# A change to a kernel

A Trainium2 kernel in Tile for eight cores. Each change is traced through the code before it is run; then its result is given, and at the end why.

## The inputs

From the reference program:

~~~python
D_MODEL = 2048
BATCH = 1
SEQ = 256
DEPTH = 2
CHUNK = 64
N_MIXERS = 4
EPS = 1e-6
N_MOD = 6
CONV_WIDTH = 31
GLA_HEADS = 4
GLA_DK = D_MODEL // (2 * GLA_HEADS)
GLA_DV = D_MODEL // GLA_HEADS
GLA_GATE_RANK = 16
GLA_GATE_TEMP = 16.0
RET_HEADS = 8
RET_DK = D_MODEL // RET_HEADS
RET_DV = 2 * RET_DK
ROPE_BASE = 10000.0
SGU_CHUNK = 128
SGU_HEADS = 8
SGU_WIDTH = 2 * D_MODEL
SGU_HEAD_DIM = SGU_WIDTH // SGU_HEADS
FFN_HIDDEN = 5632
FFN_CONV_WIDTH = 3
GLA_IN = 2 * GLA_HEADS * GLA_DK + 2 * GLA_HEADS * GLA_DV + GLA_GATE_RANK
RET_IN = 2 * RET_HEADS * RET_DK + 2 * RET_HEADS * RET_DV
kernel_name = 'hybrid_streaming_encoder_interleaved'
_drawn_inputs = setup_float32
def setup_float32(seed: int = 0) -> dict:
    key = jax.random.key(0)
    ks = iter(jax.random.split(key, 32))
    f32 = jnp.float32
    def nrm(shape, scale):
        return jax.random.normal(next(ks), shape, f32) * scale
    D, F = D_MODEL, FFN_HIDDEN
    nA, nB, nC, nD = (_n_uses(m) for m in range(N_MIXERS))
    return {
        'x': nrm((BATCH, SEQ, D), 1.0),
        'c': nrm((BATCH, D), 1.0),
        'ada_w': nrm((DEPTH, D, N_MOD * D), 0.5 * D ** -0.5),
        'ada_b': nrm((DEPTH, N_MOD * D), 0.02),
        'norm_g': 1.0 + nrm((DEPTH, 4, D), 0.05),
        'ffn_w_in': nrm((DEPTH, D, 2 * F), D ** -0.5),
        'ffn_conv_w': nrm((DEPTH, FFN_CONV_WIDTH, F), FFN_CONV_WIDTH ** -0.5),
        'ffn_conv_b': nrm((DEPTH, F), 0.02),
        'ffn_w_out': nrm((DEPTH, F, D), F ** -0.5),
        'cm_w_in': nrm((nA, D, 2 * D), D ** -0.5),
        'cm_dw_w': nrm((nA, CONV_WIDTH, D), CONV_WIDTH ** -0.5),
        'cm_dw_b': nrm((nA, D), 0.02),
        'cm_ln_g': 1.0 + nrm((nA, D), 0.05),
        'cm_ln_b': nrm((nA, D), 0.05),
        'cm_w_out': nrm((nA, D, D), D ** -0.5),
        'gla_w_in': nrm((nB, D, GLA_IN), D ** -0.5),
        'gla_w_gate': nrm((nB, GLA_GATE_RANK, GLA_HEADS * GLA_DK), GLA_GATE_RANK ** -0.5),
        'gla_b_gate': nrm((nB, GLA_HEADS * GLA_DK), 0.1),
        'gla_norm_g': 1.0 + nrm((nB, GLA_DV), 0.05),
        'gla_w_out': nrm((nB, GLA_HEADS * GLA_DV, D), (GLA_HEADS * GLA_DV) ** -0.5),
        'ret_w_in': nrm((nC, D, RET_IN), D ** -0.5),
        'ret_w_out': nrm((nC, RET_HEADS * RET_DV, D), (RET_HEADS * RET_DV) ** -0.5),
        'sgu_w_in': nrm((nD, D, 2 * SGU_WIDTH), D ** -0.5),
        'sgu_ln_g': 1.0 + nrm((nD, SGU_WIDTH), 0.05),
        'sgu_ln_b': nrm((nD, SGU_WIDTH), 0.05),
        'sgu_w_s': nrm((nD, SGU_HEADS, SGU_CHUNK, SGU_CHUNK), SGU_CHUNK ** -0.5),
        'sgu_b_s': 1.0 + nrm((nD, SGU_HEADS, SGU_CHUNK), 0.1),
        'sgu_w_out': nrm((nD, SGU_WIDTH, D), SGU_WIDTH ** -0.5),
    }
def setup_float32(seed=0):
    import zlib
    import numpy as np
    out = dict(_drawn_inputs(seed))
    spreads = {}
    factors = {'ffn_conv_b': 7.492,
     'cm_dw_b': 3.849,
     'cm_ln_g': 2.767,
     'cm_ln_b': 2.882,
     'gla_b_gate': 4.272,
     'gla_norm_g': 4.15}
    for name, (base, spread) in spreads.items():
        noise = np.random.default_rng([zlib.crc32(name.encode()), seed]).standard_normal(out[name].shape)
        drawn = base * np.exp(spread * noise) if base else spread * noise
        out[name] = __import__('jax').numpy.asarray(drawn.astype(out[name].dtype))
    for name, factor in factors.items():
        out[name] = (out[name] * factor).astype(out[name].dtype)
    return out
def setup_inputs():
    return {k: jnp.asarray(v).astype(jnp.bfloat16) for k, v in setup_float32(0).items()}
~~~

## The kernel

This version passes the check below. Parts that the changes do not touch are left out, as marked.

~~~python
import heapq
from contextlib import ExitStack
from concourse import mybir
import concourse.bass as bass
from concourse.masks import make_identity
BF = mybir.dt.bfloat16
F32 = mybir.dt.float32
I32 = mybir.dt.int32
U8 = mybir.dt.uint8
ALU = mybir.AluOpType
ACT = mybir.ActivationFunctionType
GROUP = [list(range(8))]
AXES = ("core_a", "core_b", "hbm")
D = 2048
# ... lines 15 to 20 stand in the diff
        "ffn_conv_b": (None, AXES),
        "ffn_w_out": (None, AXES, None),
        "cm_dw_w": (None, None, AXES),
# ... lines 24 to 32 left out
def bcast_mid(ap2, n):
    p, a = ap2.shape
    return ap2.unsqueeze(1).to_broadcast([p, n, a])
def bcast_last(ap2, n):
    p, a = ap2.shape
    return ap2.unsqueeze(2).to_broadcast([p, a, n])
# ... lines 39 to 41 left out
    def __call__(self, out, in_, nbytes, eng=None):
        nc = self.tc.nc
        ins = (eng or nc.sync).dma_start(out=out, in_=in_)
# ... lines 45 to 57 left out
class Event:
    def __init__(self):
        self.t, self.waiters = None, []
class Lock:
    def __init__(self, st, n):
        self.st, self.n, self.q = st, n, []
    def take(self):
        while self.n == 0:
            ev = Event()
            self.q.append(ev)
            yield ev
        self.n -= 1
    def give(self):
        self.n += 1
        if self.q:
            self.st.set(self.q.pop(0))
class Streams:
    def __init__(self):
        self.heap, self.n, self.now = [], 0, 0.0
    def spawn(self, gen, at=None):
        self.n += 1
        heapq.heappush(self.heap, (self.now if at is None else at, self.n, gen))
    def set(self, ev, delay=0.0):
        ev.t = self.now + delay
        for gen, t in ev.waiters:
            self.spawn(gen, max(t, ev.t))
        ev.waiters = []
    def run(self):
        while self.heap:
            self.now, _, gen = heapq.heappop(self.heap)
            now = self.now
# ... lines 89 to 92 left out
            if isinstance(v, Event):
                if v.t is None:
                    v.waiters.append((gen, now))
# ... lines 96 to 99 left out
def kernel(tc, ins, outs):
    E = mybir.EngineType
    with ExitStack() as ctx:
        ctx.enter_context(tc.manual_schedule(engines={E.PE, E.DVE, E.Activation, E.Pool, E.SP}))
        _body(ctx, tc, ins, outs)
MM = 0.068
TILES = [128] * 5 + [64]
def _body(ctx, tc, ins, outs):
    nc = tc.nc
    out = outs[0]
    V, S, T, P = nc.vector, nc.scalar, nc.tensor, nc.gpsimd
# ... lines 111 to 117 stand in the diff
    pmm = ctx.enter_context(tc.psum_pool(name="pmm", bufs=3))
    py = ctx.enter_context(tc.psum_pool(name="py", bufs=3))
    pms = ctx.enter_context(tc.psum_pool(name="pms", bufs=1))
    pmd = ctx.enter_context(tc.psum_pool(name="pmd", bufs=1))
# ... lines 122 to 124 left out
        return py.tile(shape, F32, name="yy", tag="yy")
    def mst(shape):
        return pms.tile(shape, F32, name="ms", tag="ms")
    def mdt(shape):
        return pmd.tile(shape, F32, name="md", tag="md")
    ld = Loader(tc, 1100000)
    st = Streams()
    ms_lock = Lock(st, 1)
    mm_lock = Lock(st, 3)
# ... lines 134 to 139 stand in the diff
    P.dma_start(out=cmrow[0:62, :], in_=ins["cm_dw_w"][0].rearrange("t (c p) -> (t c) p", p=128))
    for i, n in enumerate(("cm_dw_b", "cm_ln_g", "cm_ln_b")):
        P.dma_start(out=cmrow[62 + 2 * i:64 + 2 * i, :], in_=ins[n][0].rearrange("(c p) -> c p", p=128))
# ... lines 143 to 152 stand in the diff
    w_ada = {}
    def load_ada(l, j):
        tiles = []
        for q in range(2):
            t = wk.tile([128, 8, 256], BF, name="wk", tag="wk")
            for u in range(2):
                k = q * 8 + u * 4
                ld(t[:, u * 4:u * 4 + 4, :], ada_v[l][:, k:k + 4, j, bass.ds(pid * 256, 256)], 128 * 1024 * 2)
            tiles.append(t)
# ... lines 162 to 165 left out
        tiles = []
        for q in range(4):
            t = wk.tile([128, 4, 512], BF, name="wk", tag="wk")
# ... lines 169 to 173 left out
        tiles = []
        for q in range((nrows + 127) // 128):
            n = min(128, nrows - q * 128)
            t = wk.tile([128, D], BF, name="wk", tag="wk")
# ... lines 178 to 181 left out
        arrive[key] = ld.t + 2
# ... lines 183 to 185 left out
        tiles = []
# ... lines 187 to 192 left out
    def load_gla_in():
        w = ins["gla_w_in"][0].rearrange("(k p) n -> p k n", p=128)
        tiles = []
        for q in range(8):
            t = wk.tile([128, 2, 4, 256], BF, name="wk", tag="wk")
            for g, off in enumerate((head * 256, head * 256 + 1024, pid * 256 + 2048, pid * 256 + 4096)):
                ld(t[:, :, g, :], w[:, q * 2:(q + 1) * 2, bass.ds(off, 256)], 128 * 512 * 2)
            tiles.append(t)
        arrive["gin"] = ld.t + 2
# ... lines 202 to 207 stand in the diff
    xo = sb.tile([32, D], BF, name="rx", tag="rx")
    for h in range(2):
# ... lines 210 to 217 stand in the diff
    V.memset(ones512[:], 1.0 / 512.0)
    ones8 = cst.tile([8, 128], F32, name="ones8")
# ... lines 220 to 238 stand in the diff
        box.append(transposed(*a))
        ms_lock.give()
    def transposed(rows, nrow, ncol_tiles, name):
        ps = mst([128, ncol_tiles, nrow])
        for i in range(ncol_tiles):
            T.matmul(ps[:, i, :], rows[0:nrow, i * 128:(i + 1) * 128], ident[0:nrow, 0:nrow], start=True, stop=True)
        t = cst.tile([128, ncol_tiles, nrow], F32, name=name)
# ... lines 246 to 284 stand in the diff
    P.dma_start(out=fcrow[6:8, 0:704], in_=ins["ffn_conv_b"][:, :])
    glrow = cst.tile([4, 128], BF, name="glrow")
    P.dma_start(out=glrow[0:2, :], in_=ins["gla_b_gate"][0].rearrange("(c p) -> c p", p=128))
    P.dma_start(out=glrow[2:4, :], in_=ins["gla_norm_g"][0].rearrange("(c p) -> c p", p=128))
# ... lines 289 to 294 stand in the diff
        return modall[:, l * 6 + j, :]
    def mods(pairs):
        n = len(pairs)
        yield from md_lock.take()
        ps = mdt([128, n, 2])
        for a, (l, j) in enumerate(pairs):
            yield max(0.0, arrive["ada", l, j] - st.now)
            w = w_ada[l, j]
            for i in range(2):
                for k in range(NKT):
                    T.matmul(ps[:, a, i:i + 1], w[k // 8][:, k % 8, i * 128:(i + 1) * 128], cT[:, k:k + 1], start=(k == 0), stop=(k == NKT - 1))
                yield 0.45
# ... lines 307 to 313 stand in the diff
            (r,) = cc.sems
            inc = cc.remote_dma_broadcast_einops(every[:], mine[:], remote_sem=r, repeat="R p a i -> S p R a i")
            cc.wait_inc(r, inc, acquire=[every[:]])
        yield 3.0
# ... lines 318 to 327 stand in the diff
        yield 0.4
        for q in pairs:
            st.set(mod_ready.setdefault(q, Event()))
    for _l in range(2):
        for _j in range(6):
            mod_ready[_l, _j] = Event()
    xs = cst.tile([128, 2, NKT, 16], F32, name="xs")
    def own_x():
        yield from mm_lock.take()
        ps = mmt([128, NKT, 32])
# ... lines 338 to 342 left out
    hT = {}
    h_ready = {}
    def out_proj(actT, wts, krows):
# ... lines 346 to 368 left out
        if split < nk:
# ... lines 370 to 372 left out
            st.spawn(evac(0))
            yield part(1, split, nk)
            st.spawn(evac(1))
        else:
            for g in (0, 1):
                yield part(g, 0, nk)
                st.spawn(evac(g))
        for g in (2, 3):
            yield part(g, 0, nk)
# ... lines 382 to 408 stand in the diff
        b = sm.tile([128, 2, 256], BF, name="rb")
# ... lines 410 to 427 stand in the diff
        b = sm.tile([128, 2, 256], BF, name="rb")
# ... lines 429 to 476 stand in the diff
            ps = mmt([16, 4, 128])
            for i in range(4):
                T.matmul(ps[:, i, :], xb[:, g * 4 + i, :], ident[:], start=True, stop=True)
            if g % 2 == 0:
                S.copy(out=orow[:, g * 512:(g + 1) * 512], in_=ps[:].rearrange("p a b -> p (a b)"))
            else:
                V.tensor_copy(orow[:, g * 512:(g + 1) * 512], ps[:].rearrange("p a b -> p (a b)"))
            mm_lock.give()
        yield 1.5
        full = sb.tile([128, D], BF, name="hT", tag="hT")
        with tc.collective(replica_groups=GROUP, stream=h, shared_outs=[full[:]], sems=1) as cc:
            (r,) = cc.sems
            inc = cc.remote_dma_broadcast_einops(full[:], orow[:], remote_sem=r, repeat="R p f -> S (R p) f")
            cc.wait_inc(r, inc, acquire=[full[:]])
        nc.sync.dma_start(out=out[0, h * 128:(h + 1) * 128, :], in_=full[:])
    for l in range(2):
        for stage in ("mix", "ffn"):
            for h in range(2):
                h_ready[l, stage, h] = Event()
    glu = cst.tile([128, 2, 286], BF, name="glu")
    V.memset(glu[:, :, 0:30], 0.0)
    stats = {}
    stats_ready = {0: Event(), 1: Event()}
    def first_h(h):
        t = xnT[h]
# ... lines 502 to 508 stand in the diff
        hT[0, "mix", h] = t
    def cm_in(h):
        yield from mm_lock.take()
        ps = mmt([128, 4, 128])
        for m in (2, 3, 0, 1):
            for k in range(NKT):
                T.matmul(ps[:, m, :], w_cm_in[k // 4][:, k % 4, m * 128:(m + 1) * 128], hT[0, "mix", h][:, :, k, :], start=(k == 0), stop=(k == NKT - 1))
            yield 16 * MM
        th = sm.tile([128, 2, 128], F32, name="th")
        S.activation(out=th[:], in_=ps[:, 2:4, :], func=ACT.Tanh, scale=0.5)
        V.tensor_scalar(out=th[:], in0=th[:], scalar1=0.5, scalar2=0.5, op0=ALU.mult, op1=ALU.add)
        V.tensor_tensor(out=glu[:, :, 30 + h * 128:158 + h * 128], in0=ps[:, 0:2, :], in1=th[:], op=ALU.mult)
        mm_lock.give()
    def cm_conv(h):
        yield from mm_lock.take()
        ps = mmt([128, 2, 128])
        for c in range(2):
            for tap in range(31):
                i = tap * 2 + c
                T.matmul(ps[:, c, :], diags[i // 11][:, i % 11, :], glu[:, c, h * 128 + tap:h * 128 + tap + 128], start=(tap == 0), stop=(tap == 30))
# ... lines 529 to 551 stand in the diff
            inc = cc.remote_dma_broadcast_einops(every[:], mine[:], remote_sem=r, repeat="R p f -> S (R p) f")
            cc.wait_inc(r, inc, acquire=[every[:]])
        yield 3.5
        yield from ms_lock.take()
# ... lines 556 to 577 stand in the diff
    fcp_box = []
    def ffn_in(l, h, w):
        act = sb.tile([128, 6, 128], BF, name="fact")
        x = hT[l, "ffn", h]
        for g in range(3):
            yield from mm_lock.take()
# ... lines 584 to 604 left out
        S.copy(out=ab[0:n, j, 2 + o:130 + o], in_=ps[0:n, i, :])
        S.activation(out=cv[0:n, i, :], in_=ps[0:n, i, :], func=ACT.Identity, scale=fcp[0:n, j, l * 3 + 2:l * 3 + 3], bias=fcp[0:n, j, 6 + l:7 + l])
# ... lines 607 to 610 left out
        S.activation(out=cv[0:n, i, :], in_=cv[0:n, i, :], func=ACT.Silu)
# ... lines 612 to 622 left out
    def gla_consts():
# ... lines 624 to 626 left out
        P.affine_select(out=maskF[:], in_=maskF[:], pattern=[[1, 128]], compare_op=ALU.is_ge, fill=0.0, base=0, channel_multiplier=-1)
        P.memset(maskF[0:64, 64:128], 0.0)
        P.memset(maskB[:], 1.0)
        P.affine_select(out=maskB[:], in_=maskB[:], pattern=[[-1, 128]], compare_op=ALU.is_gt, fill=0.0, base=0, channel_multiplier=1)
# ... lines 631 to 638 left out
        gc["state"] = cst.tile([128, 2, 256], F32, name="state")
    def gate(h, gps, box):
# ... lines 641 to 643 left out
        ms_lock.give()
        yield 0.3
        yield from ms_lock.take()
        lps = mst([128, 2, 128])
# ... lines 648 to 677 stand in the diff
        x = hT[1, "mix", h]
        yield from ms_lock.take()
        gps = mst([16, 128])
        for k in range(NKT):
            T.matmul(gps[:], glow_w[:, k, :], x[:, :, k, :], start=(k == 0), stop=(k == NKT - 1))
        yield 16 * MM
        box = {}
        st.spawn(gate(h, gps, box))
        yield from mm_lock.take()
        pr4 = mmt([128, 4, 128])
        for m in range(4):
            for k in range(NKT):
# ... lines 690 to 696 stand in the diff
        for m in range(4):
            for k in range(NKT):
                T.matmul(pqk[:, m, :], w[k // 2][:, k % 2, m // 2, (m % 2) * 128:(m % 2 + 1) * 128], x[:, :, k, :], start=(k == 0), stop=(k == NKT - 1))
            yield 16 * MM
            if m == 0:
                yield from ms_lock.take()
# ... lines 703 to 726 stand in the diff
        yield from mm_lock.take()
# ... lines 728 to 734 stand in the diff
        pf = mmt([128, 2, 128])
        for c in range(2):
            T.matmul(pf[:, 0, :], kf[:, c, :], qf[:, c, :], start=(c == 0), stop=(c == 1))
        for c in range(2):
            T.matmul(pf[:, 1, :], kb[:, c, :], qb[:, c, :], start=(c == 0), stop=(c == 1))
        V.copy_predicated(sc[:], gc["F"][:], pf[:, 0, :])
        V.copy_predicated(sc[:], gc["B"][:], pf[:, 1, :])
        mm_lock.give()
        state = gc["state"]
        yield 2.0
        yield from mm_lock.take()
        po = mmt([128, 2, 128])
        inter = []
        for n in range(2):
            first = h == 0 and n == 0
            last = h == 1 and n == 1
            if not last:
                pu = yt([128, 2, 256])
# ... lines 753 to 759 stand in the diff
                if first:
                    V.tensor_copy(state[:], pu[:])
                else:
                    for c in range(2):
                        V.scalar_tensor_tensor(out=state[:, c, :], in0=state[:, c, :], scalar=bl[:, c, n:n + 1], in1=pu[:, c, :], op0=ALU.mult, op1=ALU.add)
            yield 0.9
        for m in range(2):
            T.matmul(po[:, m, :], v[:, m * 128:(m + 1) * 128], sc[:], start=(m == 0), stop=False, skip_group_check=True)
        for n, stb in inter:
            for m in range(2):
# ... lines 770 to 777 stand in the diff
        mm_lock.give()
        yield 0.6
        yp = yield from out_proj(og, w_g_out, (128, 128))
        yield from ms_lock.take()
        pq = mst([128, 128])
        for m in range(2):
            T.matmul(pq[:], ones512[:], osq[:, m, :], start=(m == 0), stop=(m == 1))
        pqv = pq[:].rearrange("p (s t) -> p s t", s=8)
        V.tensor_copy(yp[:, :, 256:272], pqv)
        V.tensor_tensor(out=yp[:, :, 272:288], in0=pqv, in1=yp[:, :, 256:272], op=ALU.subtract)
        ms_lock.give()
# ... lines 789 to 806 stand in the diff
            yp = yield from out_proj(stats[h], w_cm_out, (128, 128))
            st.spawn(chain(h, yp, 256, (0, 2), (0, 4, 3, (0, "ffn", h))))
        st.spawn(mods([(0, 5)]))
        st.spawn(mods([(1, 0), (1, 1)]))
        for h in range(2):
            yield h_ready[0, "ffn", h]
            yield max(0.0, arrive["fin", 0] - st.now)
# ... lines 814 to 819 left out
        for h in range(2):
            yield h_ready[1, "mix", h]
            yp = yield from gla(h, w["gin"])
            st.spawn(chain(h, yp, 288, (1, 2), (1, 4, 3, (1, "ffn", h))))
        st.spawn(mods([(1, 5)]))
        for h in range(2):
            yield h_ready[1, "ffn", h]
            yield max(0.0, arrive["fin", 1] - st.now)
            act = yield from ffn_in(1, h, w["fin1"])
# ... lines 829 to 837 stand in the diff
    load_ada(1, 0)
    load_ada(1, 1)
    nc.sync.dma_start(out=glow_w[:], in_=ins["gla_w_in"][0][:, 6144:6160].rearrange("(k p) n -> p k n", p=128))
    w["gin"] = load_gla_in()
    w_g_out = load_rows(ins["gla_w_out"][0], 256, "gout")
    for j in (2, 3, 4):
        load_ada(1, j)
# ... lines 845 to 850 stand in the diff
~~~

## The check

Each version is built for the chip and then run in the instruction-level simulator with its race detector on. The run must end, and the outputs must be finite and agree with the reference within bounds. A version can fail by a data race, a semaphore race, a deadlock, NaN or inf, wrong values, a read of memory that it has not written, or a refusal by the build. The simulator fills memory that was never written with NaN and refuses most reads of bytes that still belong to an earlier tile. Tile gives a tile its slot at its first write; tiles of one tag take their slots in the order in which the code first writes them, while other ready work may be reordered; a deadlock over slots is found when the kernel is built. The race detector takes semaphore waits and drains, with what follows from them, as order. Queue order serves between TensorE's matmuls and transposes, except in the row-tile case below; on another engine it does not order a compute instruction's write after an earlier compute instruction's read, whatever the distance. It also counts as data races, when nothing orders them, two engines on one PSUM bank and 32-partition quadrant, reads included; two matmuls from different row tiles of one tiling mode into one bank and quadrant; and two Pool instructions in which different Q7 cores both read or both write the same 16 partitions, the cores being counted from each operand's start partition. A wait on an engine's compute instruction covers its earlier compute instructions. Most reads of SBUF or PSUM bytes last written under another tensor's name are refused, padding included.

## Change 1, to the kernel above

~~~diff
--- before.py
+++ after.py
@@ -15,6 +15,7 @@
 EPS = 1e-6
 NKT = 16
 MAGIC = 1597463007.0
+RK, RKA, RKB, RKC = -0.6786998184424563, 1.715445854072534, 1.1376248471743717, 1.276027938545032
 def input_shard_spec():
     return {
         "ffn_conv_w": (None, None, AXES),
@@ -111,7 +112,7 @@
     pid = nc.sync.partition_id()
     head = nc.sync.snap(pid // 2)
     cst = ctx.enter_context(tc.sbuf_pool(name="cst", bufs=1))
-    wk = ctx.enter_context(tc.sbuf_pool(name="wk", bufs=18))
+    wk = ctx.enter_context(tc.sbuf_pool(name="wk", bufs=17))
     wf = ctx.enter_context(tc.sbuf_pool(name="wf", bufs=18))
     sb = ctx.enter_context(tc.sbuf_pool(name="sb", bufs=2))
     sm = ctx.enter_context(tc.sbuf_pool(name="sm", bufs=1))
@@ -134,6 +135,8 @@
     md_lock = Lock(st, 1)
     crow = cst.tile([16, 128], BF, name="crow")
     P.dma_start(out=crow[:], in_=ins["c"][0].rearrange("(k p) -> k p", p=128))
+    ident = cst.tile([128, 128], BF, name="ident")
+    make_identity(nc, ident[:])
     ngrow = cst.tile([128, 128], BF, name="ngrow")
     P.dma_start(out=ngrow[:], in_=ins["norm_g"].rearrange("l i (k p) -> (l i k) p", p=128))
     cmrow = cst.tile([68, 128], BF, name="cmrow")
@@ -143,10 +146,12 @@
     arrive = {}
     xin = ins["x"][0]
     xr = []
-    for h in range(2):
+    def load_x(h):
         t = sb.tile([128, D], BF, name="yp", tag="yp")
         ld(t[:], xin[h * 128:(h + 1) * 128, :], 128 * D * 2)
         xr.append(t)
+        arrive["x", h] = ld.t + 1.2
+    load_x(0)
     abrow = cst.tile([12, 256], BF, name="abrow")
     nc.sync.dma_start(out=abrow[:], in_=ins["ada_b"].rearrange("l (j c) -> (l j) c", j=6)[:, bass.ds(pid * 256, 256)])
     ada_v = [ins["ada_w"][l].rearrange("(k p) (j c) -> p k j c", p=128, j=6) for l in range(2)]
@@ -202,6 +207,7 @@
         return tiles
     load_ada(0, 0)
     load_ada(0, 1)
+    load_x(1)
     w_cm_in = load_cm_in()
     load_ada(0, 2)
     w_cm_out = load_rows(ins["cm_w_out"][0], 256, "cout")
@@ -210,8 +216,6 @@
         nc.sync.dma_start(out=xo[h * 16:(h + 1) * 16, :], in_=xin[bass.ds(pid * 16 + h * 128, 16), :])
     load_ada(0, 3)
     load_ada(0, 4)
-    ident = cst.tile([128, 128], BF, name="ident")
-    make_identity(nc, ident[:])
     onesD = cst.tile([128, 128], BF, name="onesD")
     V.memset(onesD[:], 1.0 / D)
     ones512 = cst.tile([128, 128], BF, name="ones512")
@@ -220,19 +224,21 @@
     V.memset(ones8[:], 1.0 / D)
     onesc = cst.tile([128, 1], F32, name="onesc")
     V.memset(onesc[:], 1.0)
-    def rsqrt(src, n, v=None):
-        have = v is not None
-        if not have:
-            v = sm.tile([128, n], F32, name=f"rv{n}")
-        y = sm.tile([128, n], F32, name=f"ry{n}")
-        t = sm.tile([128, n], F32, name=f"rt{n}")
-        if not have:
-            V.tensor_scalar(out=v[:], in0=src, scalar1=EPS, scalar2=None, op0=ALU.add)
+    def rsqrt(v, n, dt=0.21):
+        y = sm.tile([128, n], F32, name=f"ry{n}", bufs=2)
+        a = sm.tile([128, n], F32, name=f"ra{n}", bufs=2)
+        b = sm.tile([128, n], F32, name=f"rb{n}", bufs=2)
         V.tensor_scalar(out=y[:].bitcast(I32), in0=v[:].bitcast(I32), scalar1=-0.5, scalar2=MAGIC, op0=ALU.mult, op1=ALU.add)
-        for _ in range(3):
-            V.scalar_tensor_tensor(out=t[:], in0=v[:], scalar=-0.5, in1=y[:], op0=ALU.mult, op1=ALU.mult)
-            V.tensor_tensor(out=t[:], in0=t[:], in1=y[:], op=ALU.mult)
-            V.scalar_tensor_tensor(out=y[:], in0=t[:], scalar=1.5, in1=y[:], op0=ALU.add, op1=ALU.mult)
+        yield dt
+        V.tensor_tensor(out=a[:], in0=y[:], in1=y[:], op=ALU.mult)
+        yield dt
+        V.scalar_tensor_tensor(out=a[:], in0=a[:], scalar=RK, in1=v[:], op0=ALU.mult, op1=ALU.mult)
+        yield dt
+        V.scalar_tensor_tensor(out=b[:], in0=a[:], scalar=RKB, in1=a[:], op0=ALU.add, op1=ALU.mult)
+        V.scalar_tensor_tensor(out=y[:], in0=a[:], scalar=RKA, in1=y[:], op0=ALU.add, op1=ALU.mult)
+        yield dt
+        V.scalar_tensor_tensor(out=y[:], in0=b[:], scalar=RKC, in1=y[:], op0=ALU.add, op1=ALU.mult)
+        yield dt
         return y
     def late_transposed(box, *a):
         yield from ms_lock.take()
@@ -246,39 +252,66 @@
         V.tensor_copy(t[:], ps[:])
         return t
     csil = cst.tile([16, 128], BF, name="csil")
-    S.activation(out=csil[:], in_=crow[:], func=ACT.Silu)
-    cps = mst([128, 16])
-    T.matmul(cps[:], csil[:], ident[0:16, 0:16], start=True, stop=True)
     cT = cst.tile([128, 16], BF, name="cT")
-    V.tensor_copy(cT[:], cps[:])
-    ng = transposed(ngrow, 128, 1, "ng")
-    ngv = ng[:, 0, :].rearrange("p (l i k) -> p l i k", l=2, i=4)
+    boxes = {}
+    def prep():
+        S.activation(out=csil[:], in_=crow[:], func=ACT.Silu)
+        yield from ms_lock.take()
+        cps = mst([128, 16])
+        T.matmul(cps[:], csil[:], ident[0:16, 0:16], start=True, stop=True)
+        V.tensor_copy(cT[:], cps[:])
+        ms_lock.give()
+        yield 0.2
+        for n, a in (("ng", (ngrow, 128, 1, "ng")), ("cmp", (cmrow, 68, 1, "cmp")), ("adab", (abrow, 12, 2, "adab"))):
+            box = []
+            yield from late_transposed(box, *a)
+            boxes[n] = box[0]
+            yield 0.3
+        yield 1.0
+        st.spawn(build_diags())
     ss = cst.tile([128, 2], F32, name="ss")
-    xnT = []
-    for h in range(2):
+    xnT = {}
+    xn_ready = {0: Event(), 1: Event()}
+    def xnorm(h):
+        yield arrive["x", h] - st.now
         t = sb.tile([128, 8, NKT, 16], BF, name="hT")
         S.activation(out=t[:].rearrange("p r k t -> p (r k t)"), in_=xr[h][:], func=ACT.Square, scale=float(D) ** -0.5, accum_out=ss[:, h:h + 1])
-        rs0 = rsqrt(ss[:, h:h + 1], 1)
-        V.tensor_scalar(out=xr[h][:], in0=xr[h][:], scalar1=rs0[:], scalar2=None, op0=ALU.mult)
+        yield 1.2
+        v = sm.tile([128, 1], F32, name="rv1", bufs=2)
+        V.tensor_scalar(out=v[:], in0=ss[:, h:h + 1], scalar1=EPS, scalar2=None, op0=ALU.add)
+        yield 0.2
+        rs0 = yield from rsqrt(v, 1)
+        for g in range(2):
+            V.tensor_scalar(out=xr[h][:, g * 1024:(g + 1) * 1024], in0=xr[h][:, g * 1024:(g + 1) * 1024], scalar1=rs0[:], scalar2=None, op0=ALU.mult)
         for g in range(4):
+            yield from mm_lock.take()
             ps = mmt([128, 4, 128])
             for i in range(4):
                 k = g * 4 + i
                 T.matmul(ps[:, i, :], xr[h][:, k * 128:(k + 1) * 128], ident[:], start=True, stop=True)
+            yield 0.45
             o = t[:, :, g * 4:(g + 1) * 4, :].rearrange("p r k t -> p k r t")
             i_ = ps[:].rearrange("p k (r t) -> p k r t", t=16)
             if g % 2 == 0:
                 S.copy(out=o, in_=i_)
             else:
                 V.tensor_copy(o, i_)
-        xnT.append(t)
-    adab = transposed(abrow, 12, 2, "adab")
-    adabv = adab[:].rearrange("p i (l j) -> p l j i", l=2)
-    cmp_ = transposed(cmrow, 68, 1, "cmp")
+            mm_lock.give()
+        xnT[h] = t
+        st.set(xn_ready[h], 0.5)
     diags = [wf.tile([128, 11, 128], BF, name="wf", tag="wf") for _ in range(6)]
-    for i in range(62):
-        eng = P if i % 3 == 2 else V
-        eng.tensor_scalar(out=diags[i // 11][:, i % 11, :], in0=ident[:], scalar1=cmp_[:, 0, i:i + 1], scalar2=None, op0=ALU.mult)
+    for d in diags:
+        V.memset(d[:, :, 0:1], 0.0)
+    def build_diags():
+        for i in range(62):
+            w = boxes["cmp"][:, 0, i:i + 1]
+            o = diags[i // 11][:, i % 11, :]
+            if i % 5 < 3:
+                V.tensor_scalar(out=o, in0=ident[:], scalar1=w, scalar2=None, op0=ALU.mult)
+                yield 0.17
+            else:
+                S.activation(out=o, in_=ident[:], func=ACT.Copy, scale=w)
+                yield 0.1
     fcrow = cst.tile([8, 768], BF, name="fcrow")
     V.memset(fcrow[:, 704:768], 0.0)
     P.dma_start(out=fcrow[0:6, 0:704], in_=ins["ffn_conv_w"].rearrange("l t c -> (l t) c"))
@@ -289,6 +322,8 @@
     wgate = cst.tile([16, 256], BF, name="wgate")
     P.dma_start(out=wgate[:], in_=ins["gla_w_gate"][0])
     glow_w = cst.tile([128, NKT, 16], BF, name="glow_w")
+    def ngv():
+        return boxes["ng"][:, 0, :].rearrange("p (l i k) -> p l i k", l=2, i=4)
     modall = cst.tile([128, 12, NKT], F32, name="modall")
     mod_ready = {}
     def mod(l, j):
@@ -307,7 +342,7 @@
         mine = sm.tile([128, n, 2], F32, name=f"mine{n}")
         yield 0.2
         l0, j0 = pairs[0]
-        V.tensor_tensor(out=mine[:], in0=ps[:], in1=adab[:, :, l0 * 6 + j0:l0 * 6 + j0 + n].rearrange("p i a -> p a i"), op=ALU.add)
+        V.tensor_tensor(out=mine[:], in0=ps[:], in1=boxes["adab"][:, :, l0 * 6 + j0:l0 * 6 + j0 + n].rearrange("p i a -> p a i"), op=ALU.add)
         md_lock.give()
         every = sm.tile([128, 8, n, 2], F32, name=f"every{n}")
         with tc.collective(replica_groups=GROUP, stream="m", shared_outs=[every[:]], sems=1) as cc:
@@ -318,10 +353,10 @@
         for a, (l, j) in enumerate(pairs):
             dst = modall[:, l * 6 + j, :].rearrange("p (r i) -> p r i", i=2)
             if j in (1, 4):
-                gi = ngv[:, l, 0 if j == 1 else 2, :].rearrange("p (r i) -> p r i", i=2)
+                gi = ngv()[:, l, 0 if j == 1 else 2, :].rearrange("p (r i) -> p r i", i=2)
                 V.scalar_tensor_tensor(out=dst, in0=every[:, :, a, :], scalar=1.0, in1=gi, op0=ALU.add, op1=ALU.mult)
             elif j in (2, 5):
-                gi = ngv[:, l, 1 if j == 2 else 3, :].rearrange("p (r i) -> p r i", i=2)
+                gi = ngv()[:, l, 1 if j == 2 else 3, :].rearrange("p (r i) -> p r i", i=2)
                 V.tensor_tensor(out=dst, in0=every[:, :, a, :], in1=gi, op=ALU.mult)
             else:
                 V.tensor_copy(dst, every[:, :, a, :])
@@ -382,27 +417,20 @@
             st.spawn(evac(g))
         return yp
     def scatter(h, yp, nf):
-        yield 0.9
+        yield 0.8
         rx = sb.tile([128, 8, nf], BF, name="rx", tag="rx")
         with tc.collective(replica_groups=GROUP, stream=h, shared_outs=[rx[:]], sems=1) as cc:
             (r,) = cc.sems
             inc = cc.remote_dma_broadcast_einops(rx[:], yp[:, :, 0:nf], remote_sem=r, rearrange="R p S f -> S p R f")
             cc.wait_inc(r, inc, acquire=[rx[:]])
-        yield 3.8
+        yield 3.0
         return rx
-    def meansq(src):
-        sq = sm.tile([128, NKT, 16], BF, name="sq")
-        S.activation(out=sq[:], in_=src, func=ACT.Square)
-        yield 0.5
+    def stats3(src, n, box):
         yield from ms_lock.take()
-        ps = mst([128, 16])
+        ps = mst([128, n * 16])
         for k in range(NKT):
-            T.matmul(ps[:], onesD[:], sq[:, k, :], start=(k == 0), stop=(k == NKT - 1))
-        yield 0.65
-        v = sm.tile([128, 16], F32, name="msv", bufs=2)
-        V.tensor_scalar(out=v[:], in0=ps[:], scalar1=EPS, scalar2=None, op0=ALU.add)
-        ms_lock.give()
-        return v
+            T.matmul(ps[:], onesD[:], src[:, k, :], start=(k == 0), stop=(k == NKT - 1))
+        box.append(ps)
     def reduce8(rx):
         a = sm.tile([128, 4, 256], BF, name="ra")
         V.tensor_tensor(out=a[:], in0=rx[:, 0:4, 0:256], in1=rx[:, 4:8, 0:256], op=ALU.add)
@@ -410,18 +438,21 @@
         V.tensor_tensor(out=b[:], in0=a[:, 0:2, :], in1=a[:, 2:4, :], op=ALU.add)
         y = sm.tile([128, 256], F32, name="y", bufs=2)
         V.tensor_tensor(out=y[:], in0=b[:, 0, :], in1=b[:, 1, :], op=ALU.add)
-        yield 1.7
+        yield 1.65
         return y
     def reduce_gla(rx):
-        ms = sm.tile([128, 4, 16], F32, name="hms")
+        hl = sm.tile([128, 4, 32], F32, name="hl", bufs=2)
         pr = rx[:, :, 256:288].rearrange("p (h two) t -> p h two t", two=2)
-        hl = sm.tile([128, 4, 32], F32, name="hl")
         V.tensor_tensor(out=hl[:], in0=pr[:, :, 0, :], in1=pr[:, :, 1, :], op=ALU.add)
-        V.tensor_tensor(out=ms[:], in0=hl[:, :, 0:16], in1=hl[:, :, 16:32], op=ALU.add)
+        yield 0.3
+        ms = sm.tile([128, 64], F32, name="hms", bufs=2)
+        V.scalar_tensor_tensor(out=ms[:].rearrange("p (h t) -> p h t", h=4), in0=hl[:, :, 0:16], scalar=EPS, in1=hl[:, :, 16:32], op0=ALU.add, op1=ALU.add)
+        yield 0.1
         a = sm.tile([128, 4, 256], BF, name="ra")
         pv = rx[:, :, 0:256].rearrange("p (h two) f -> p h two f", two=2)
         V.tensor_tensor(out=a[:], in0=pv[:, :, 0, :], in1=pv[:, :, 1, :], op=ALU.add)
-        rs = rsqrt(ms[:].rearrange("p h t -> p (h t)"), 64)
+        yield 0.5
+        rs = yield from rsqrt(ms, 64, 0.25)
         for hh in range(4):
             av = a[:, hh, :].rearrange("p (k t) -> p k t", t=16)
             V.tensor_tensor(out=av, in0=av, in1=bcast_mid(rs[:, hh * 16:(hh + 1) * 16], NKT), op=ALU.mult)
@@ -429,48 +460,94 @@
         V.tensor_tensor(out=b[:], in0=a[:, 0:2, :], in1=a[:, 2:4, :], op=ALU.add)
         y = sm.tile([128, 256], F32, name="y", bufs=2)
         V.tensor_tensor(out=y[:], in0=b[:, 0, :], in1=b[:, 1, :], op=ALU.add)
-        yield 5.5
+        yield 2.3
         return y
-    def residual(h, y, l, j):
-        yv = y[:].rearrange("p (k t) -> p k t", t=16)
-        ps = yield from meansq(yv)
-        yield mod_ready[l, j]
-        gy = sm.tile([128, NKT, 16], F32, name="gy")
-        V.tensor_tensor(out=gy[:], in0=yv, in1=bcast_last(mod(l, j), 16), op=ALU.mult)
-        rs = rsqrt(None, 16, ps)
-        V.tensor_tensor(out=gy[:], in0=gy[:], in1=bcast_mid(rs[:], NKT), op=ALU.mult)
-        V.tensor_tensor(out=xs[:, h, :, :], in0=xs[:, h, :, :], in1=gy[:], op=ALU.add)
-        yield 3.2
-    def next_h(h, l, js, jb, ev):
-        xv = xs[:, h, :, :]
-        ps = yield from meansq(xv)
-        yield mod_ready[l, js]
-        xg = sm.tile([128, NKT, 16], F32, name="xg")
-        V.tensor_tensor(out=xg[:], in0=xv, in1=bcast_last(mod(l, js), 16), op=ALU.mult)
-        rs = rsqrt(None, 16, ps)
-        V.tensor_tensor(out=xg[:], in0=xg[:], in1=bcast_mid(rs[:], NKT), op=ALU.mult)
-        mine = sm.tile([128, NKT, 16], BF, name="hmine")
-        V.tensor_tensor(out=mine[:], in0=xg[:], in1=bcast_last(mod(l, jb), 16), op=ALU.add)
-        yield 3.2
-        t = sb.tile([128, 8, NKT, 16], BF, name="hT")
-        with tc.collective(replica_groups=GROUP, stream=h, shared_outs=[t[:]], sems=1) as cc:
-            (r,) = cc.sems
-            inc = cc.remote_dma_broadcast_einops(t[:], mine[:], remote_sem=r, repeat="R p k t -> S p R k t")
-            cc.wait_inc(r, inc, acquire=[t[:]])
-        hT[ev] = t
-        st.set(h_ready[ev], 3.5)
+    sxx = {}
+    def own_stats():
+        yield 0.4
+        sq = sm.tile([128, NKT, 48], BF, name="sq", bufs=2)
+        S.activation(out=sq[:, :, 0:32].rearrange("p k (h t) -> p h k t", h=2), in_=xs[:], func=ACT.Square)
+        yield 0.7
+        box = []
+        yield from stats3(sq[:, :, 0:32], 2, box)
+        yield 0.8
+        m = cst.tile([128, 2, 16], F32, name="sxx")
+        V.tensor_copy(m[:].rearrange("p h t -> p (h t)"), box[0][:])
+        ms_lock.give()
+        for h in range(2):
+            sxx[h] = m[:, h, :]
     def chain(h, yp, nf, gate, nxt):
         rx = yield from scatter(h, yp, nf)
         y = yield from (reduce8(rx) if nf == 256 else reduce_gla(rx))
-        yield from residual(h, y, *gate)
-        if nxt is not None:
-            l, js, jb, ev = nxt
-            yield from next_h(h, l, js, jb, ev)
-        else:
-            yield from finish(h)
-    def finish(h):
-        xb = sm.tile([128, NKT, 16], BF, name="xb")
-        V.tensor_copy(xb[:], xs[:, h, :, :])
+        yv = y[:].rearrange("p (k t) -> p k t", t=16)
+        xv = xs[:, h, :, :]
+        sq = sm.tile([128, NKT, 48], BF, name="sq", bufs=2)
+        n = 3 if nxt is not None else 1
+        S.activation(out=sq[:, :, 0:16], in_=yv, func=ACT.Square)
+        yield mod_ready[gate]
+        gy = sm.tile([128, NKT, 16], F32, name="gy", bufs=2)
+        V.tensor_tensor(out=gy[:], in0=yv, in1=bcast_last(mod(*gate), 16), op=ALU.mult)
+        yield 0.45
+        if n == 3:
+            V.tensor_tensor(out=sq[:, :, 16:32], in0=xv, in1=gy[:], op=ALU.mult)
+            S.activation(out=sq[:, :, 32:48], in_=gy[:], func=ACT.Square)
+            yield 0.5
+        box = []
+        yield from stats3(sq[:, :, 0:n * 16], n, box)
+        yield 0.8
+        ps = box[0]
+        v = sm.tile([128, 16], F32, name="v1", bufs=2)
+        V.tensor_scalar(out=v[:], in0=ps[:, 0:16], scalar1=EPS, scalar2=None, op0=ALU.add)
+        if n == 3:
+            cd = sm.tile([128, 32], F32, name="cd", bufs=2)
+            V.tensor_copy(cd[:], ps[:, 16:48])
+        ms_lock.give()
+        yield 0.2
+        r = yield from rsqrt(v, 16)
+        gr = sm.tile([128, NKT, 16], F32, name="gr", bufs=2)
+        if n == 1:
+            V.tensor_tensor(out=gr[:], in0=gy[:], in1=bcast_mid(r[:], NKT), op=ALU.mult)
+            yield 0.42
+            xb = sm.tile([128, NKT, 16], BF, name="xb", bufs=2)
+            V.tensor_tensor(out=xb[:], in0=xv, in1=gr[:], op=ALU.add)
+            yield 0.42
+            yield from finish(h, xb)
+            return
+        l, js, jb, ev = nxt
+        yield mod_ready[l, js]
+        yield mod_ready[l, jb]
+        t = sm.tile([128, 16], F32, name="t1", bufs=2)
+        V.tensor_tensor(out=t[:], in0=cd[:, 16:32], in1=r[:], op=ALU.mult)
+        V.tensor_tensor(out=gr[:], in0=gy[:], in1=bcast_mid(r[:], NKT), op=ALU.mult)
+        yield 0.1
+        V.scalar_tensor_tensor(out=t[:], in0=cd[:, 0:16], scalar=2.0, in1=t[:], op0=ALU.mult, op1=ALU.add)
+        yield 0.21
+        V.tensor_tensor(out=t[:], in0=t[:], in1=r[:], op=ALU.mult)
+        V.tensor_tensor(out=xv, in0=xv, in1=gr[:], op=ALU.add)
+        yield 0.1
+        sn = sm.tile([128, 16], F32, name=f"sn{h}", bufs=2)
+        V.tensor_tensor(out=sn[:], in0=t[:], in1=sxx[h], op=ALU.add)
+        sxx[h] = sn[:]
+        yield 0.21
+        v2 = sm.tile([128, 16], F32, name="v2", bufs=2)
+        V.tensor_scalar(out=v2[:], in0=sn[:], scalar1=0.0, scalar2=EPS, op0=ALU.max, op1=ALU.add)
+        xg = sm.tile([128, NKT, 16], F32, name="xg", bufs=2)
+        V.tensor_tensor(out=xg[:], in0=xv, in1=bcast_last(mod(l, js), 16), op=ALU.mult)
+        yield 0.1
+        r2 = yield from rsqrt(v2, 16)
+        V.tensor_tensor(out=xg[:], in0=xg[:], in1=bcast_mid(r2[:], NKT), op=ALU.mult)
+        yield 0.42
+        mine = sm.tile([128, NKT, 16], BF, name="hmine", bufs=2)
+        V.tensor_tensor(out=mine[:], in0=xg[:], in1=bcast_last(mod(l, jb), 16), op=ALU.add)
+        yield 0.42
+        t = sb.tile([128, 8, NKT, 16], BF, name="hT")
+        with tc.collective(replica_groups=GROUP, stream=h, shared_outs=[t[:]], sems=1) as cc:
+            (rs,) = cc.sems
+            inc = cc.remote_dma_broadcast_einops(t[:], mine[:], remote_sem=rs, repeat="R p k t -> S p R k t")
+            cc.wait_inc(rs, inc, acquire=[t[:]])
+        hT[ev] = t
+        st.set(h_ready[ev], 3.0)
+    def finish(h, xb):
         orow = sb.tile([16, D], BF, name="yp", tag="yp")
         for g in range(4):
             yield from mm_lock.take()
@@ -502,7 +579,7 @@
         for k in range(NKT):
             o = t[:, :, k, :]
             i_ = o
-            if k % 2 == 0:
+            if k % 3 < 2:
                 V.tensor_scalar(out=o, in0=i_, scalar1=mod(0, 1)[:, k:k + 1], scalar2=mod(0, 0)[:, k:k + 1], op0=ALU.mult, op1=ALU.add)
             else:
                 S.activation(out=o, in_=i_, func=ACT.Identity, scale=mod(0, 1)[:, k:k + 1], bias=mod(0, 0)[:, k:k + 1])
@@ -529,23 +606,24 @@
             yield 31 * MM
         st.spawn(cm_stats(h, ps))
     def cm_stats(h, ps):
-        z = sm.tile([128, 2, 128], F32, name=f"z{h}")
-        z2 = sm.tile([128, 2, 128], F32, name="z2")
+        zz = sm.tile([128, 2, 2, 128], F32, name="zz", bufs=2)
+        z = zz[:, 0]
         for c in range(2):
-            S.activation(out=z[:, c, :], in_=ps[:, c, :], func=ACT.Identity, bias=cmp_[:, 0, 62 + c:63 + c])
-            S.activation(out=z2[:, c, :], in_=ps[:, c, :], func=ACT.Square, bias=cmp_[:, 0, 62 + c:63 + c])
+            S.activation(out=zz[:, 0, c, :], in_=ps[:, c, :], func=ACT.Identity, bias=boxes["cmp"][:, 0, 62 + c:63 + c])
+            S.activation(out=zz[:, 1, c, :], in_=ps[:, c, :], func=ACT.Square, bias=boxes["cmp"][:, 0, 62 + c:63 + c])
         mm_lock.give()
-        yield 0.9
+        yield 0.95
+        zs = sm.tile([128, 2, 128], F32, name="zs", bufs=2)
+        V.tensor_tensor(out=zs[:], in0=zz[:, :, 0, :], in1=zz[:, :, 1, :], op=ALU.add)
+        yield 0.45
         yield from ms_lock.take()
-        sp = mst([1, 2, 128])
-        for c in range(2):
-            T.matmul(sp[:, 0, :], onesc[:], z[:, c, :], start=(c == 0), stop=(c == 1))
-        for c in range(2):
-            T.matmul(sp[:, 1, :], onesc[:], z2[:, c, :], start=(c == 0), stop=(c == 1))
-        yield 1.3
-        mine = sm.tile([1, 256], F32, name="stm")
-        V.tensor_copy(mine[:].rearrange("p (a t) -> p a t", a=2), sp[:])
+        sp = mst([1, 256])
+        T.matmul(sp[:], onesc[:], zs[:].rearrange("p a t -> p (a t)"), start=True, stop=True)
+        yield 0.7
+        mine = sm.tile([1, 256], F32, name="stm", bufs=2)
+        V.tensor_copy(mine[:], sp[:])
         ms_lock.give()
+        yield 0.2
         every = sm.tile([8, 256], F32, name=f"ste{h}")
         with tc.collective(replica_groups=GROUP, stream=h, shared_outs=[every[:]], sems=1) as cc:
             (r,) = cc.sems
@@ -556,22 +634,26 @@
         ps2 = mst([128, 2, 128])
         T.matmul(ps2[:].rearrange("p a t -> p (a t)"), ones8[:], every[:], start=True, stop=True)
         yield 0.7
-        mu = sm.tile([128, 128], F32, name="mu")
+        mu = sm.tile([128, 128], F32, name="mu", bufs=2)
         V.tensor_copy(mu[:], ps2[:, 0, :])
-        var = sm.tile([128, 128], F32, name="var")
+        yield 0.25
+        var = sm.tile([128, 128], F32, name="var", bufs=2)
         V.tensor_tensor(out=var[:], in0=mu[:], in1=mu[:], op=ALU.mult)
-        V.tensor_tensor(out=z[:], in0=z[:], in1=bcast_mid(mu[:], 2), op=ALU.subtract)
+        V.tensor_tensor(out=z, in0=z, in1=bcast_mid(mu[:], 2), op=ALU.subtract)
+        yield 0.45
         V.tensor_tensor(out=var[:], in0=ps2[:, 1, :], in1=var[:], op=ALU.subtract)
         ms_lock.give()
-        V.tensor_scalar(out=var[:], in0=var[:], scalar1=0.0, scalar2=None, op0=ALU.max)
-        rs = rsqrt(var[:], 128)
-        V.tensor_tensor(out=z[:], in0=z[:], in1=bcast_mid(rs[:], 2), op=ALU.mult)
-        yield 4.5
+        yield 0.3
+        V.tensor_scalar(out=var[:], in0=var[:], scalar1=0.0, scalar2=EPS, op0=ALU.max, op1=ALU.add)
+        yield 0.3
+        rs = yield from rsqrt(var, 128, 0.3)
+        V.tensor_tensor(out=z, in0=z, in1=bcast_mid(rs[:], 2), op=ALU.mult)
+        yield 0.45
         act = sm.tile([128, 2, 128], BF, name=f"cact{h}")
         for c in range(2):
-            S.activation(out=act[:, c, :], in_=z[:, c, :], func=ACT.Silu, scale=cmp_[:, 0, 64 + c:65 + c], bias=cmp_[:, 0, 66 + c:67 + c])
+            S.activation(out=act[:, c, :], in_=z[:, c, :], func=ACT.Silu, scale=boxes["cmp"][:, 0, 64 + c:65 + c], bias=boxes["cmp"][:, 0, 66 + c:67 + c])
         stats[h] = act
-        st.set(stats_ready[h], 0.5)
+        st.set(stats_ready[h], 0.6)
     abuf = {}
     abuf[0] = abuf[1] = cst.tile([128, 6, 258], BF, name="abuf")
     V.memset(abuf[0][:, :, 0:2], 0.0)
@@ -648,30 +730,30 @@
         for c in range(2):
             T.matmul(lps[:, c, :], wgate[:, c * 128:(c + 1) * 128], gl[:], start=True, stop=True)
         yield 0.5
-        lg = sm.tile([128, 2, 128], F32, name="lg")
+        lg = sm.tile([128, 2, 128], F32, name="lg", tag="zs", bufs=2)
         for c in range(2):
             V.tensor_scalar(out=lg[:, c, :], in0=lps[:, c, :], scalar1=glp_box[0][:, 0, c:c + 1], scalar2=None, op0=ALU.add)
         ms_lock.give()
         yield 0.6
-        na = sm.tile([128, 2, 128], F32, name="na")
+        na = sm.tile([128, 2, 128], F32, name="na", tag="zs", bufs=2)
         S.activation(out=na[:], in_=lg[:], func=ACT.Abs)
         S.activation(out=na[:], in_=na[:], func=ACT.Exp, scale=-1.0)
         S.activation(out=na[:], in_=na[:], func=ACT.Ln, bias=1.0)
         yield 2.8
         V.scalar_tensor_tensor(out=lg[:], in0=lg[:], scalar=0.0, in1=na[:], op0=ALU.min, op1=ALU.subtract)
-        b = sm.tile([128, 2, 128], F32, name="b")
+        b = sm.tile([128, 2, 128], F32, name="b", tag="stm", bufs=2)
         V.tensor_tensor_scan(out=b[:].rearrange("p c t -> p (c t)"), data0=gc["reset"][:].rearrange("p a b t -> p (a b t)"), data1=lg[:].rearrange("p c t -> p (c t)"), initial=0.0, op0=ALU.mult, op1=ALU.add)
-        ep = sm.tile([128, 2, 128], F32, name="ep")
-        en = sm.tile([128, 2, 128], F32, name="en")
-        ek = sm.tile([128, 2, 2, 64], F32, name="ek")
+        epn = sm.tile([128, 2, 2, 128], F32, name="zz", bufs=2)
+        ep, en = epn[:, 0], epn[:, 1]
+        ek = sm.tile([128, 2, 2, 64], F32, name="lg2", tag="stm", bufs=2)
         bl = sm.tile([128, 2, 2], F32, name="bl")
         b4 = b[:].rearrange("p c (n t) -> p c n t", n=2)
         V.tensor_tensor(out=ek[:], in0=b4[:, :, :, 63:64].to_broadcast([128, 2, 2, 64]), in1=b4, op=ALU.subtract)
         yield 1.6
-        S.activation(out=ep[:], in_=b[:], func=ACT.Exp, scale=1.0 / 16)
-        S.activation(out=en[:], in_=b[:], func=ACT.Exp, scale=-1.0 / 16)
+        S.activation(out=ep, in_=b[:], func=ACT.Exp, scale=1.0 / 16)
+        S.activation(out=en, in_=b[:], func=ACT.Exp, scale=-1.0 / 16)
         S.activation(out=ek[:], in_=ek[:], func=ACT.Exp, scale=1.0 / 16)
-        V.tensor_copy(bl[:], ep[:].rearrange("p c (n t) -> p c n t", n=2)[:, :, :, 63])
+        V.tensor_copy(bl[:], ep.rearrange("p c (n t) -> p c n t", n=2)[:, :, :, 63])
         box.update(ep=ep, en=en, ek=ek, bl=bl)
     glp_box = []
     def gla(h, w):
@@ -690,7 +772,7 @@
                 T.matmul(pr4[:, m, :], w[k // 2][:, k % 2, 2 + m // 2, (m % 2) * 128:(m % 2 + 1) * 128], x[:, :, k, :], start=(k == 0), stop=(k == NKT - 1))
             yield 16 * MM
             if m == 1:
-                vT = sm.tile([128, 2, 128], BF, name="vT")
+                vT = sm.tile([128, 2, 128], BF, name="vT", tag="ra128", bufs=2)
                 V.tensor_copy(vT[:], pr4[:, 0:2, :])
         yield from mm_lock.take()
         pqk = mmt([128, 4, 128])
@@ -703,24 +785,24 @@
                 pv = mst([128, 256])
                 for mm_ in range(2):
                     T.matmul(pv[:, mm_ * 128:(mm_ + 1) * 128], vT[:, mm_, :], ident[:], start=True, stop=True)
-                v = sm.tile([128, 256], BF, name="v")
+                v = sm.tile([128, 256], BF, name="v", tag="ra128", bufs=2)
                 V.tensor_copy(v[:], pv[:])
                 ms_lock.give()
         yield 0.1
         ep, en, ek, bl = box["ep"], box["en"], box["ek"], box["bl"]
-        sr = sm.tile([128, 2, 128], F32, name="sr")
-        S.activation(out=sr[:], in_=pr4[:, 2:4, :], func=ACT.Silu)
+        sr = sm.tile([128, 2, 2, 128], F32, name="zz", bufs=2)[:, 0]
+        S.activation(out=sr, in_=pr4[:, 2:4, :], func=ACT.Silu)
         mm_lock.give()
-        qf = sm.tile([128, 2, 128], BF, name="qf")
-        qb = sm.tile([128, 2, 128], BF, name="qb")
-        kf = sm.tile([128, 2, 128], BF, name="kf")
-        kb = sm.tile([128, 2, 128], BF, name="kb")
-        ks = sm.tile([128, 2, 128], BF, name="ks")
+        qf = sm.tile([128, 2, 128], BF, name="qf", tag="var", bufs=2)
+        qb = sm.tile([128, 2, 128], BF, name="qb", tag="var", bufs=2)
+        kf = sm.tile([128, 2, 128], BF, name="kf", tag="mu", bufs=2)
+        kb = sm.tile([128, 2, 128], BF, name="kb", tag="mu", bufs=2)
+        ks = sm.tile([128, 2, 128], BF, name="ks", tag="ry128", bufs=2)
         V.tensor_tensor(out=ks[:], in0=pqk[:, 2:4, :], in1=ek[:].rearrange("p c n t -> p c (n t)"), op=ALU.mult)
-        V.scalar_tensor_tensor(out=qf[:], in0=pqk[:, 0:2, :], scalar=1.0 / 16, in1=ep[:], op0=ALU.mult, op1=ALU.mult)
-        V.tensor_tensor(out=kf[:], in0=pqk[:, 2:4, :], in1=en[:], op=ALU.mult)
-        V.scalar_tensor_tensor(out=qb[:], in0=pqk[:, 0:2, :], scalar=1.0 / 16, in1=en[:], op0=ALU.mult, op1=ALU.mult)
-        V.tensor_tensor(out=kb[:], in0=pqk[:, 2:4, :], in1=ep[:], op=ALU.mult)
+        V.scalar_tensor_tensor(out=qf[:], in0=pqk[:, 0:2, :], scalar=1.0 / 16, in1=ep, op0=ALU.mult, op1=ALU.mult)
+        V.tensor_tensor(out=kf[:], in0=pqk[:, 2:4, :], in1=en, op=ALU.mult)
+        V.scalar_tensor_tensor(out=qb[:], in0=pqk[:, 0:2, :], scalar=1.0 / 16, in1=en, op0=ALU.mult, op1=ALU.mult)
+        V.tensor_tensor(out=kb[:], in0=pqk[:, 2:4, :], in1=ep, op=ALU.mult)
         mm_lock.give()
         sc = sm.tile([128, 128], BF, name="sc")
         V.memset(sc[:], 0.0)
@@ -728,7 +810,7 @@
         pk = mmt([128, 2, 128])
         for c in range(2):
             T.matmul(pk[:, c, :], ks[:, c, :], ident[:], start=True, stop=True)
-        kst = sm.tile([128, 256], BF, name="kst")
+        kst = sm.tile([128, 256], BF, name="kst", tag="ry128", bufs=2)
         S.copy(out=kst[:], in_=pk[:].rearrange("p c d -> p (c d)"))
         mm_lock.give()
         yield from mm_lock.take()
@@ -753,7 +835,7 @@
                 for c in range(2):
                     T.matmul(pu[:, c, :], kst[n * 64:(n + 1) * 64, c * 128:(c + 1) * 128], v[n * 64:(n + 1) * 64, :], start=True, stop=True)
             if not first:
-                stb = sm.tile([128, 2, 256], BF, name=f"stb{n}")
+                stb = sm.tile([128, 2, 256], BF, name=f"stb{n}", tag=f"ste{n}")
                 S.copy(out=stb[:], in_=state[:])
                 inter.append((n, stb))
             if not last:
@@ -770,8 +852,8 @@
                 for c in range(2):
                     T.matmul(po[:, m, n * 64:(n + 1) * 64], stb[:, c, m * 128:(m + 1) * 128], qf[:, c, n * 64:(n + 1) * 64], start=False, stop=(c == 1), skip_group_check=True)
         yield 0.9
-        og = sm.tile([128, 2, 128], BF, name="og")
-        osq = sm.tile([128, 2, 128], BF, name="osq")
+        og = sm.tile([128, 2, 128], BF, name="og", tag="rb128", bufs=2)
+        osq = sm.tile([128, 2, 128], BF, name="osq", tag="rb128", bufs=2)
         for m in range(2):
             V.scalar_tensor_tensor(out=og[:, m, :], in0=po[:, m, :], scalar=glp_box[0][:, 0, 2 + m:3 + m], in1=sr[:, m, :], op0=ALU.mult, op1=ALU.mult)
         S.activation(out=osq[:], in_=po[:], func=ACT.Square)
@@ -789,18 +871,18 @@
         return yp
     w = {}
     def main():
-        yield mod_ready[0, 1]
-        first_h(0)
-        yield 1.0
-        st.spawn(iter_of(first_h, 1))
-        yield from cm_in(0)
-        yield 0.1
-        yield from cm_in(1)
-        yield from cm_conv(0)
-        yield from cm_conv(1)
+        for h in range(2):
+            yield mod_ready[0, 1]
+            yield xn_ready[h]
+            first_h(h)
+            yield 0.5
+            yield from cm_in(h)
+            yield 1.0
+            yield from cm_conv(h)
         yield from late_transposed(fcp_box, fcrow, 8, 6, "fcp")
         yield from late_transposed(glp_box, glrow, 4, 1, "glp")
         yield from own_x()
+        yield from own_stats()
         st.spawn(mods([(0, 2), (0, 3), (0, 4)]))
         for h in range(2):
             yield stats_ready[h]
@@ -829,9 +911,6 @@
             yield max(0.0, arrive["fout1"] - st.now)
             yp = yield from out_proj(act, w["fout1"], TILES)
             st.spawn(chain(h, yp, 256, (1, 5), None))
-    def iter_of(f, *a):
-        f(*a)
-        yield 0.0
     w["fin0"] = load_ffn_in(0)
     w["fout0"] = load_rows(ins["ffn_w_out"][0], 704, "fout0")
     load_ada(0, 5)
@@ -845,6 +924,9 @@
     w["fin1"] = load_ffn_in(1)
     load_ada(1, 5)
     w["fout1"] = load_rows(ins["ffn_w_out"][1], 704, "fout1")
+    st.spawn(prep())
     st.spawn(mods([(0, 0), (0, 1)]))
+    for h in range(2):
+        st.spawn(xnorm(h))
     st.spawn(main())
     st.run()
~~~

### Trace

1. Hunks in order.
- Constants RK, RKA, RKB, RKC.
- Pool `wk` goes from 18 to 17 slots.
- `ident` is built early on Pool. `load_x` splits the x loads, with `load_x(1)` after two ada loads.
- `rsqrt` becomes a generator with tags `ry{n}`, `ra{n}`, `rb{n}`, two slots each.
- `prep`, `xnorm` and `build_diags` become streams. `diags` get a column memset in `wf`.
- `adab`, `cmp_` and `ng` move into `boxes`.
- `scatter` delays change, `meansq` gives way to `stats3`, and `reduce_gla` gains yields.
- `own_stats` is new, and `chain` absorbs residual and next_h.
- `first_h` splits 2:1 between engines. `cm_stats` uses `zz`, `zs`, `stm`, `mu`, `var`.
- GLA temporaries share the tags `zs`, `stm`, `zz`, `ra128`, `var`, `mu`, `ry128`, `rb128`, `ste{n}`.
- `main` is reordered, and spawns are added at the end.

2. Does `wk` with 17 slots deadlock? The load order is ada00 (2), ada01 (2), cm_in (4), ada02 (2), cout (2), ada03 and ada04 (4), which makes 16. Then come fout0 (6), ada05 (2), ada10 and ada11 (4), gin (8), gout (2), ada12 to ada14 (6). The first blocked load is inside fout0 and needs ada00, which is released by the first `mods`; that needs only tiles 1 to 4 and `cT`.
The mods for (1,0) and (1,1) may precede fout0's matmuls on PE. Then fout0 6 + ada05 2 + ada1x 4 = 12 slots are live, below 17. Before GLA, gin 8 + gout 2 + ada12 to ada14 6 = 16, also below 17. The spawn of (1,2) to (1,4) lies in left-out lines; if fout0 were still held, 22 would exceed 18 as well as 17. No new cycle is seen.

3. Is the order of first writes in `wf` kept? `build_diags` now runs inside `st.run()`, after `load_ffn_in(0)` is traced. The line `V.memset(d[:, :, 0:1], 0.0)` writes all six diag tiles before those loads, so they still take their slots first.

4. Are all 62 diags written before `cm_conv(0)` reads them? `prep` yields 0.2 + 3×0.3 + 1.0 = 2.1. Then 38 vector pieces of 0.17 (6.46) and 24 scalar pieces of 0.1 (2.4) end near 10.96.
`main` needs mod_ready: arrival at least 2, four yields of 0.45, 0.2, 3.0 and 0.4, so at least 7.4. Then 0.5, 64×0.068 = 4.35 and 1.0 put the conv at 13.25 or later. The tap index i = 61 uses `diags[5]`, column 6; slots 7 to 10 stay unread. The read follows the write by at least about 2.3, whatever the loader's rate.

5. `cT` and `boxes`: does a reader run ahead? `prep` is spawned before `mods` and writes `cT` before its first yield. `ng`, `cmp` and `adab` appear near 0.2, 0.5 and 0.8. `mods` reads `boxes["adab"]` only after four 0.45 yields, and `ngv()` later still. `ident` is built by `make_identity` in the opening code. This closes.

6. `rsqrt` algebra. At v·y² = 1, a = −0.6787, a + RKA = 1.03675, b = −0.6787×0.45892 = −0.31147, b + RKC = 0.96456, and the product is 1.0000. The derivative in u is −0.6787×(0.96456 + 1.03675×(−0.21977)) = −0.500, the right slope. EPS is now added by each caller: `v`, `v1`, `v2`, `var`, and through `scalar=EPS` in `reduce_gla`. None is missing.

7. `xnorm`: `yp` holds both x tiles. `t` serves as the Square dump and is then overwritten by the transposes, in one tile. The psum tile is taken under `mm_lock` and given back after its evacuation is traced. `hT` goes slot 0 to h = 0 and slot 1 to h = 1. `first_h(h)` waits on `xn_ready[h]`.

8. Chain statistics. The mean of (x + r·gy)² is sxx + 2r·m(x·gy) + r²·m(gy²). `cd[:, 0:16]` is the cross term and `cd[:, 16:32]` the square. t = m(gy²)·r, then 2·cross + t, then ·r, then + `sxx[h]`: correct. `sq[:, :, 16:32]` reads xv before `xv` is updated, and Tile tracks that order. `stats3` writes 48 fp32 columns in one bank, each matmul covering the same range, with start only at k = 0. For n = 1 only columns 0:16 are written and read.

9. `sxx[h]` lifetime: `sn{h}` has two slots, and each new `sn` reads the former one, so two suffice. `own_stats` finishes inside `main` before any chain is spawned, so the key exists.

10. Slots with two chains in flight. `ry16` is allocated twice per chain, but `r` is last read before `r2` is written, so at most two are live. `gy`, `gr`, `xg`, `cd`, `v1` and `hmine` are one per chain with two slots.
The suspect is `ra` with one slot in `reduce_gla`, where `a` now lives across about 1.75 of yields. Could the second chain write `ra` meanwhile and block the vector queue? The second GLA chain is spawned only after all of `gla(1)`, at least eight groups of 16×0.068 (8.7) later. No overlap.

11. `cm_stats`: `zz[:, :, 0, :] + zz[:, :, 1, :]` sums the two channel tiles for both z and z²; a single [1,256] fp32 matmul replaces four. `var` reads one PSUM operand only, as the Trainium skill's PSUM page demands of VectorE. Both halves in flight fit the two slots of each tag.

12. GLA aliases. In `zz` the order is cm0, cm1, epn0, sr0, epn1, sr1; epn1 needs epn0, dead after `kb`, and sr1 needs sr0, dead after `og`. In `stm`, b and ek alternate, ek0 dying at `ks`. `ra128` holds vT and v, `ry128` ks and kst, `var` qf and qb, `mu` kf and kb, `rb128` og and osq, each 512 bytes, equal to [128,128] fp32. `ste0` and `ste1` are 1024 bytes, like stb; their remote writes are waited for by `cc.wait_inc` before the alias. `gla(1)` begins after `gla(0)` has traced all its reads, so no slot wait looks forward.

13. Is `box["ep"]` filled in time? The gate's printed yields sum to about 5.8; `gla` reaches the box after 8.8. A chain may hold `ms_lock` for 0.8 in between, and some margin remains.

14. Space: the `sm` items printed grow by roughly 2.6 KiB, and `wk` gives back 4 KiB ([128,8,256] bf16). The net falls.

15. Legality: `S.activation(func=ACT.Copy, scale=w)` takes a per-partition fp32 [128,1] scale, which the ScalarE page allows as a pointer operand. The memset and the scalar write to one diag column are on two engines, but the tile's history orders them.

16. Weighing: no fault was found. The riskiest new access is the conv's read of the diags filled by a separate stream; it closes on the counts of step 4. What remains uncertain is the left-out lines and the builder's view of `ACT.Copy` with an AP scale. The forecast is a pass.

Verdict before the run: it passes the check (chance of passing: 77 in 100).

### Result

The version passed the check.

## Why change 1 passed

A near version deadlocked:

~~~text
concourse.bass_interp.DeadlockException: Deadlock detected!
Tile wk_264 (needed by I-265, InstDMACopy from kernel.py::45) is waiting for a slot of tag 'wk' (without tag= or offset=, a tile's tag is its name) of pool 'wk' (bufs=17); all of that tag's slots are held by wk_143, wk_146, wk_149, wk_152, wk_157, wk_160, wk_163, wk_166, wk_169, wk_172, wk_175, wk_178, wk_184, wk_187, wk_190, wk_193, wk_261.
If the tiles on a line above must be live at the same time, raise bufs= for their tag or give some of them another tag.
Core 0, ins I-266, InstDMACopy from kernel.py::45 deadlocked waiting for instruction I-265, InstDMACopy from kernel.py::45 to start in instruction I-266
[cut]
~~~

From that version to this one:

~~~diff
--- before.py
+++ after.py
@@ -301,4 +301,6 @@
         st.set(xn_ready[h], 0.5)
     diags = [wf.tile([128, 11, 128], BF, name="wf", tag="wf") for _ in range(6)]
+    for d in diags:
+        V.memset(d[:, :, 0:1], 0.0)
     def build_diags():
         for i in range(62):
~~~

The place most easily broken is the order of first writes in `wf`. The code holds six diag tiles there, in an 18-slot tag shared with the feed-forward input weights. Their real fill moved into `build_diags`, traced only in `st.run()`, after `load_ffn_in(0)` and `load_ffn_in(1)`. The rule that decides is Tile's: a tile gets its slot at its first write, and tiles of one tag are first written in code order. `V.memset(d[:, :, 0:1], 0.0)` keeps the diags ahead of those loads.

Without it the diags queue behind the second set of weights. The message shows `wk_264` waiting with all 17 `wk` slots held: recounted from the load order, sixteen earlier tiles, then `wk_261`, likely fout0's first. The later weight loads stand behind it on the sync queue. The first diag write likely blocks VectorE, so `xnorm` cannot finish and TensorE stalls before the `mods` matmuls that would release the ada tiles. The message names only the `wk` end; the VectorE and TensorE links are likely, and the tile count of `load_ffn_in` is left out. The two versions differ only in the memset, so `bufs=17` alone is not the cause.

On a chip. No chip run of this version is shown, and a pass in the simulator leaves that open.

The trace in hindsight. The forecast was right. Step 3 decided it: the memset line gives the diags their `wf` slots before the weight loads, though the cycle it prevents was not traced. One clause of step 2 proves too narrow: it says that the first `mods` "needs only tiles 1 to 4 and `cT`". In the near version those tiles were loaded and the copy into `cT` stood ahead of any diag write, yet `wk_143` to `wk_152` were still held, so what stands ahead of those matmuls on TensorE counts too. The recounts agree: 16 `wk` tiles before fout0, 38 and 24 diag pieces ending at 10.96, a conv start of 13.25 or later, gate yields of 5.8, and `sm` growth near 2.6 KiB. Step 2 took the matching slot counts partly from left-out loader lines; the near message's 17 holders agree with them. The result settles the doubts of steps 2 and 16 about left-out lines and `ACT.Copy` with a pointer scale, for the build and the simulator only.

To carry over. When the fill of pooled tiles moves into code traced later, check that each tile's first write still precedes those of later tiles of its tag, and follow a blocked write through its engine queue to other pools.
